# A change to a kernel

A Trainium2 kernel in Tile for eight cores. Each change is traced through the code before it is run; then its result is given, and at the end why.

## The reference

~~~python
import math
import jax, jax.numpy as jnp
from jax import lax
import numpy as np
D_MODEL = 1024
BATCH = 1
SEQ = 1024
DEPTH = 1
CHUNK = 64
HEAD_DIM = 64
N_HEADS_FOX = 8
N_HEADS_CHUNK = 8
WIDTH_FOX = N_HEADS_FOX * HEAD_DIM
WIDTH_CHUNK = N_HEADS_CHUNK * HEAD_DIM
LEFT_CHUNKS = 8
BAND_CHUNKS = LEFT_CHUNKS + 1
REL_CLIP = 128
Q_BLOCK = 128
D_FF = 2816
CONV_WIDTH = 3
LN_EPS = 1e-5
N_MOD = 6
PROJ_SIZES = (WIDTH_FOX, WIDTH_FOX, WIDTH_FOX, N_HEADS_FOX,
              WIDTH_CHUNK, WIDTH_CHUNK, WIDTH_CHUNK, D_MODEL, D_MODEL)
PROJ_COLS = sum(PROJ_SIZES)
kernel_name = "fox_chunkattn_gated_hybrid_deepnorm_adaln"
def _layer_norm(x, gain=None, bias=None):
    xf = x.astype(jnp.float32)
    mu = jnp.mean(xf, axis=-1, keepdims=True)
    var = jnp.mean(jnp.square(xf - mu), axis=-1, keepdims=True)
    y = (xf - mu) * lax.rsqrt(var + LN_EPS)
    if gain is not None:
        y = y * gain.astype(jnp.float32) + bias.astype(jnp.float32)
    return y.astype(x.dtype)
def _forgetting_attention(q, k, v, f_logit):
    b, s, h, dh = q.shape
    n_blk = s // Q_BLOCK
    log_f = jax.nn.log_sigmoid(f_logit.astype(jnp.float32))
    cum = jnp.cumsum(log_f, axis=1).transpose(0, 2, 1)
    scale = 1.0 / math.sqrt(dh)
    k_pos = jnp.arange(s)
    q_blocks = q.reshape(b, n_blk, Q_BLOCK, h, dh).transpose(1, 0, 2, 3, 4)
    cum_blocks = cum.reshape(b, h, n_blk, Q_BLOCK).transpose(2, 0, 1, 3)
    neg = jnp.finfo(jnp.float32).min
    def block(args):
        qb, cq, i = args
        q_pos = i * Q_BLOCK + jnp.arange(Q_BLOCK)
        logits = jnp.einsum('bqhd,bkhd->bhqk', qb, k).astype(jnp.float32) * scale
        logits = logits + cq[:, :, :, None] - cum[:, :, None, :]
        mask = k_pos[None, :] <= q_pos[:, None]
        logits = jnp.where(mask[None, None], logits, neg)
        p = jax.nn.softmax(logits, axis=-1).astype(v.dtype)
        return jnp.einsum('bhqk,bkhd->bqhd', p, v)
    out = lax.map(block, (q_blocks, cum_blocks, jnp.arange(n_blk)))
    return out.transpose(1, 0, 2, 3, 4).reshape(b, s, h * dh)
def _chunk_band_attention(q, k, v, rel_table):
    b, s, h, dh = q.shape
    n_c = s // CHUNK
    band = BAND_CHUNKS * CHUNK
    qc = q.reshape(b, n_c, CHUNK, h, dh)
    pad = ((0, 0), (LEFT_CHUNKS, 0), (0, 0), (0, 0), (0, 0))
    kp = jnp.pad(k.reshape(b, n_c, CHUNK, h, dh), pad)
    vp = jnp.pad(v.reshape(b, n_c, CHUNK, h, dh), pad)
    band_idx = jnp.arange(n_c)[:, None] + jnp.arange(BAND_CHUNKS)[None, :]
    kb = kp[:, band_idx].reshape(b, n_c, band, h, dh)
    vb = vp[:, band_idx].reshape(b, n_c, band, h, dh)
    valid = jnp.repeat(band_idx >= LEFT_CHUNKS, CHUNK, axis=1)
    q_off = LEFT_CHUNKS * CHUNK + np.arange(CHUNK)
    rel = np.clip(q_off[:, None] - np.arange(band)[None, :], -REL_CLIP, REL_CLIP) + REL_CLIP
    bias = rel_table[:, rel].astype(jnp.float32)
    scale = 1.0 / math.sqrt(dh)
    logits = jnp.einsum('bcqhd,bckhd->bchqk', qc, kb).astype(jnp.float32) * scale
    logits = logits + bias[None, None]
    logits = jnp.where(valid[None, :, None, None, :], logits, jnp.finfo(jnp.float32).min)
    p = jax.nn.softmax(logits, axis=-1).astype(v.dtype)
    out = jnp.einsum('bchqk,bckhd->bcqhd', p, vb)
    return out.reshape(b, s, h * dh)
def _causal_depthwise_conv(u, w, bias):
    s = u.shape[1]
    up = jnp.pad(u, ((0, 0), (CONV_WIDTH - 1, 0), (0, 0)))
    y = bias
    for j in range(CONV_WIDTH):
        y = y + w[j] * up[:, j:j + s]
    return y
def setup_float32(seed: int = 0) -> dict:
    key = jax.random.key(0)
    ks = jax.random.split(key, 20)
    beta = (8.0 * DEPTH) ** -0.25
    f32 = jnp.float32
    nrm = lambda k, shape: jax.random.normal(k, shape, f32)
    col_scale = np.concatenate([
        np.ones(2 * WIDTH_FOX), beta * np.ones(WIDTH_FOX), 0.5 * np.ones(N_HEADS_FOX),
        np.ones(2 * WIDTH_CHUNK), beta * np.ones(WIDTH_CHUNK), np.ones(2 * D_MODEL)]).astype(np.float32)
    w_in = nrm(ks[2], (DEPTH, D_MODEL, PROJ_COLS)) * (D_MODEL ** -0.5) * jnp.asarray(col_scale)
    b_f = jnp.linspace(1.0, 5.0, N_HEADS_FOX, dtype=f32)[None, :] + 0.1 * nrm(ks[3], (DEPTH, N_HEADS_FOX))
    rel_bias = 0.5 * nrm(ks[4], (DEPTH, N_HEADS_CHUNK, 2 * REL_CLIP + 1))
    w_br_fox = nrm(ks[5], (DEPTH, WIDTH_FOX, D_MODEL)) * WIDTH_FOX ** -0.5
    w_br_chunk = nrm(ks[6], (DEPTH, WIDTH_CHUNK, D_MODEL)) * WIDTH_CHUNK ** -0.5
    w_out = nrm(ks[7], (DEPTH, D_MODEL, D_MODEL)) * (D_MODEL ** -0.5) * beta
    w_up = nrm(ks[8], (DEPTH, D_MODEL, 2 * D_FF)) * D_MODEL ** -0.5
    conv_w = 0.3 * nrm(ks[9], (DEPTH, CONV_WIDTH, 2 * D_FF)) + jnp.array([0.0, 0.0, 1.0], f32)[None, :, None]
    conv_b = 0.01 * nrm(ks[10], (DEPTH, 2 * D_FF))
    w_down = nrm(ks[11], (DEPTH, D_FF, D_MODEL)) * (D_FF ** -0.5) * beta
    w_ada = 0.2 * nrm(ks[12], (DEPTH, D_MODEL, N_MOD * D_MODEL)) * D_MODEL ** -0.5
    b_ada = 0.01 * nrm(ks[13], (DEPTH, N_MOD * D_MODEL))
    ln1_g = 1.0 + 0.05 * nrm(ks[14], (DEPTH, D_MODEL))
    ln1_b = 0.01 * nrm(ks[15], (DEPTH, D_MODEL))
    ln2_g = 1.0 + 0.05 * nrm(ks[16], (DEPTH, D_MODEL))
    ln2_b = 0.01 * nrm(ks[17], (DEPTH, D_MODEL))
    x = nrm(ks[0], (BATCH, SEQ, D_MODEL))
    c = nrm(ks[1], (BATCH, D_MODEL))
    return {"x": x, "c": c, "w_in": w_in, "b_f": b_f, "rel_bias": rel_bias,
            "w_br_fox": w_br_fox, "w_br_chunk": w_br_chunk, "w_out": w_out,
            "w_up": w_up, "conv_w": conv_w, "conv_b": conv_b, "w_down": w_down,
            "w_ada": w_ada, "b_ada": b_ada, "ln1_g": ln1_g, "ln1_b": ln1_b,
            "ln2_g": ln2_g, "ln2_b": ln2_b}
def reference_float32(x, c, w_in, b_f, rel_bias, w_br_fox, w_br_chunk, w_out, w_up, conv_w,
              conv_b, w_down, w_ada, b_ada, ln1_g, ln1_b, ln2_g, ln2_b):
    alpha = (2.0 * DEPTH) ** 0.25
    b, s, _ = x.shape
    split_points = list(np.cumsum(PROJ_SIZES)[:-1])
    cond = jax.nn.silu(c)
    for l in range(DEPTH):
        mod = cond @ w_ada[l] + b_ada[l]
        sh1, sc1, g1, sh2, sc2, g2 = jnp.split(mod[:, None, :], N_MOD, axis=-1)
        h = _layer_norm(x) * (1.0 + sc1) + sh1
        proj = h @ w_in[l]
        q_a, k_a, v_a, f_a, q_c, k_c, v_c, gate_a, gate_c = jnp.split(proj, split_points, axis=-1)
        heads_a = lambda t: t.reshape(b, s, N_HEADS_FOX, HEAD_DIM)
        heads_c = lambda t: t.reshape(b, s, N_HEADS_CHUNK, HEAD_DIM)
        o_a = _forgetting_attention(heads_a(q_a), heads_a(k_a), heads_a(v_a), f_a + b_f[l])
        o_c = _chunk_band_attention(heads_c(q_c), heads_c(k_c), heads_c(v_c), rel_bias[l])
        merged = (jax.nn.sigmoid(gate_a) * (o_a @ w_br_fox[l])
                  + jax.nn.sigmoid(gate_c) * (o_c @ w_br_chunk[l]))
        mix = merged @ w_out[l]
        x = _layer_norm(alpha * x + (1.0 + g1) * mix, ln1_g[l], ln1_b[l])
        h = _layer_norm(x) * (1.0 + sc2) + sh2
        u = _causal_depthwise_conv(h @ w_up[l], conv_w[l], conv_b[l])
        a, val = jnp.split(u, 2, axis=-1)
        y = (jax.nn.silu(a) * val) @ w_down[l]
        x = _layer_norm(alpha * x + (1.0 + g2) * y, ln2_g[l], ln2_b[l])
    return x
_drawn_inputs = setup_float32
def setup_float32(seed=0):
    import zlib
    import numpy as np
    out = dict(_drawn_inputs(seed))
    spreads = {}
    factors = {'rel_bias': 6.987, 'conv_b': 8.0, 'b_ada': 6.538, 'ln1_b': 5.338, 'ln2_b': 5.76}
    for name, (base, spread) in spreads.items():
        noise = np.random.default_rng([zlib.crc32(name.encode()), seed]).standard_normal(out[name].shape)
        drawn = base * np.exp(spread * noise) if base else spread * noise
        out[name] = __import__('jax').numpy.asarray(drawn.astype(out[name].dtype))
    for name, factor in factors.items():
        out[name] = (out[name] * factor).astype(out[name].dtype)
    return out
def setup_inputs():
    return {k: jnp.asarray(v).astype(jnp.bfloat16) for k, v in setup_float32(0).items()}
def reference(**inputs):
    out = reference_float32(**{k: v.astype(jnp.float32) for k, v in inputs.items()})
    return jax.tree.map(lambda v: v.astype(jnp.bfloat16), out)
~~~

## The kernel

This version passes the check below. Lines that stand in the diff are not repeated here, as marked.

~~~python
import math
from contextlib import ExitStack
import concourse.bass as bass
import concourse.tile as tile
from concourse import mybir
from concourse.replica_groups import get_cc_xor_peer_info
BF = mybir.dt.bfloat16
F32 = mybir.dt.float32
AF = mybir.ActivationFunctionType
OP = mybir.AluOpType
AX = mybir.AxisListType
ET = mybir.EngineType
RG = [list(range(8))]
ALL = ("core_a", "core_b", "hbm")
ALPHA = 2.0 ** 0.25
EPS = 1e-5
NEG = -1.0e30
SYNC = mybir.DependencyInfo(mybir.DependencyClass.Sync, mybir.DependencyReason.DATA)
def input_shard_spec():
    return {
        "x": (None, ALL, None),
        "c": (None, ALL),
        "w_ada": (None, ALL, None),
        "rel_bias": (None, ALL, None),
        "b_f": (None, ALL),
    }
def kernel(tc, ins, outs):
    with ExitStack() as ctx:
        _body(tc, ins, outs, ctx)
def _body(tc, ins, outs, ctx):
    nc = tc.nc
    V, A, G, T, SP = nc.vector, nc.scalar, nc.gpsimd, nc.tensor, nc.sync
    pid = SP.partition_id()
    w_in = ins["w_in"][0].rearrange("(k p) c -> p k c", p=128)
    w_up = ins["w_up"][0].rearrange("(k p) c -> p k c", p=128)
    ctx.enter_context(tc.manual_schedule(engines={ET.PE, ET.SP}))
    cst = ctx.enter_context(tc.sbuf_pool(name="cst", bufs=1))
    dr = ctx.enter_context(tc.tile_pool(name="dr", bufs=1, space=bass.MemoryType.DRAM))
    wk = ctx.enter_context(tc.sbuf_pool(name="wk", bufs=2))
    def tl(shape, dt, name):
        return cst.tile(shape, dt, name=name)
    def after(inst, dep, why="order"):
        tc.add_manual_dep(inst.ins, dep.ins.name, SYNC, reason=why)
    modE = tl([128, 8, 16], F32, "modE")
    modL = tl([128, 8, 32], F32, "modL")
# ... lines 46 to 56 stand in the diff
    A.dma_start(out=wada[:, 0:2048], in_=ins["w_ada"][0][:, 0:2048])
    bada = tl([48, 128], BF, "bada")
    A.dma_start(out=bada[:], in_=ins["b_ada"][0].rearrange("(j p) -> j p", p=128))
    W1 = tl([128, 8, 128], BF, "W1")
    W2 = tl([128, 8, 128], BF, "W2")
    W3 = tl([128, 8, 129], BF, "W3")
    WG = tl([128, 8, 2, 128], BF, "WG")
    SP.dma_start(out=W1[:, :, 0:64], in_=w_in[:, :, bass.ds(pid * 64, 64)])
# ... lines 65 to 70 stand in the diff
    T4 = tl([128, 128], BF, "T4")
    U = tl([128, 128], F32, "U")
    one32 = tl([128, 128], F32, "one32")
    onebf = tl([128, 128], BF, "onebf")
    half = tl([128, 1], F32, "half")
    def aff(t, cmp, base, fill, pat, cm):
        G.affine_select(out=t[:], in_=t[:], compare_op=cmp, fill=fill, base=base, pattern=pat, channel_multiplier=cm)
    V.memset(ident[:], 0.0)
    aff(ident, OP.not_equal, 0, 1.0, [[-1, 128]], 1)
    V.memset(half[:], -0.5)
    V.memset(J[:], 0.0)
    V.memset(Mst[:], 0.0)
    V.memset(T4[:], 0.0)
    V.memset(T4[0:64, 64:128], NEG)
# ... lines 85 to 99 stand in the diff
        for i, s in enumerate(srcs):
            V.bn_stats(st[:, i, :], s)
# ... lines 102 to 108 stand in the diff
        n = cc.remote_dma_broadcast_einops(out_ap, in_ap, remote_sem=s, **kw)
        cc.wait_inc(s, n, acquire=[out_ap])
    psctx = ExitStack()
# ... lines 112 to 117 stand in the diff
    th = wk.tile([128, 1], F32, name="th_c")
    A.activation(th[:], c_sb[:], AF.Tanh, scale=0.5)
# ... lines 120 to 213 stand in the diff
    mt = wk.tile([128, 16], F32, name="mtE")
    V.tensor_reduce(out=mt[:], in_=modE[:].rearrange("p r j -> p j r"), axis=AX.X, op=OP.add)
    V.tensor_tensor(out=mod[:, 0:16], in0=mt[:], in1=bT[:, 0:16], op=OP.add)
    h1T = tl([128, 8192], BF, "bigA").rearrange("p (k t) -> p k t", k=8)
    psq = [bank(i) for i in range(4)]
    for j in range(4):
        for kk in range(2):
            k = 2 * j + kk
            V.tensor_scalar(h1T[:, k, :].rearrange("p (r t) -> p r t", r=8), ev1[j][:, :, kk, :],
                            mod[:, 8 + k:9 + k], mod[:, k:k + 1], OP.mult, OP.add)
            for w, W in enumerate((W2, W1)):
                for hf in range(2):
                    T.matmul(psq[2 * w + hf][:], lhsT=W[:, k, :], rhs=h1T[:, k, hf * 512:(hf + 1) * 512],
                             start=k == 0, stop=k == 7)
    for w in range(2):
        QT, KT = ((QTc, KTn), (QTa, KTa))[w]
        for hf in range(2):
            s = slice(hf * 512, hf * 512 + 512)
            p = psq[2 * w + hf]
            A.mul(QT[0:64, s], p[0:64, :], 0.125)
# ... lines 234 to 241 stand in the diff
        for i in range(n):
            t = t0 + i
            for k in range(8):
                T.matmul(pv[:, i, :], lhsT=h1T[:, k, t * 128:(t + 1) * 128], rhs=W3[:, k, :],
                         start=k == 0, stop=k == 7)
# ... lines 247 to 257 stand in the diff
        fa = wk.tile([128, 8], F32, name="fa")
        V.scalar_tensor_tensor(fa[:], fl[:], -1.0, fl[:], OP.mult, OP.max)
        fe = wk.tile([128, 8], F32, name="fe")
        A.activation(fe[:], fa[:], AF.Exp, scale=-1.0)
        fn = wk.tile([128, 8], F32, name="fn")
        A.activation(fn[:], fe[:], AF.Ln, bias=1.0)
        ls = wk.tile([128, 8], F32, name="ls")
        V.scalar_tensor_tensor(ls[:], fl[:], 0.0, fn[:], OP.min, OP.subtract)
        return ls
    ls = cum_scalar()
    def cum_mm():
        pc = bank(6, (128, 8))
        T.matmul(pc[:], lhsT=U[:], rhs=ls[:], start=True, stop=False)
        for t in range(7):
            T.matmul(pc[:, t + 1:8], lhsT=one32[:], rhs=ls[:, t:t + 1].broadcast_to([128, 7 - t]),
                     start=False, stop=t == 6)
        ncum = wk.tile([128, 8], F32, name="ncum")
        V.tensor_scalar(ncum[:], pc[:], -1.0, None, OP.mult)
        V.tensor_copy(hml[:, :, 64], ncum[:])
        r1 = wk.tile([128, 8], F32, name="r1")
        V.tensor_tensor(out=r1[:], in0=ncum[:], in1=hml[:, :, 64], op=OP.subtract)
        V.tensor_copy(hml[:, :, 65], r1[:])
        V.tensor_tensor(out=hml[:, :, 66], in0=r1[:], in1=hml[:, :, 65], op=OP.subtract)
    def cum_rows():
        for hf in range(2):
            pr = bank(6)
# ... lines 284 to 290 stand in the diff
    g1b = tl([128, 1024], BF, "g1b")
    g2b = tl([128, 1024], BF, "g2b")
    cw = tl([128, 6, 4], F32, "cw")
    PJ = [(0, 128), (128, 128), (256, 96)]
    def gate_half(g, hf):
        box = {}
        def mm(k):
            if k == 0:
                box["p"] = bank(6)
            T.matmul(box["p"][:], lhsT=WG[:, k, g, :], rhs=h1T[:, k, hf * 512:(hf + 1) * 512], start=k == 0, stop=k == 7)
            if k == 7:
                A.activation(tg[:, g, hf * 512:(hf + 1) * 512], box["p"][:], AF.Tanh, scale=0.5)
                if g == 1 and hf == 1:
                    send(tgr[:], tg[:].rearrange("p g (s t) -> p g s t", s=8), rearrange="R p g S t -> S p R g t")
        return [lambda k=k: mm(k) for k in range(8)]
    def mod_late():
        mt2 = wk.tile([128, 32], F32, name="mtL")
        V.tensor_reduce(out=mt2[:], in_=modL[:].rearrange("p r j -> p j r"), axis=AX.X, op=OP.add)
        V.tensor_tensor(out=mod[:, 16:48], in0=mt2[:], in1=bT[:, 16:48], op=OP.add)
        V.tensor_scalar(mod[:, 32:40], mod[:, 32:40], 1.0, None, OP.add)
    def colscale(o, dst, hf):
        gs = wk.tile([128, 4], F32, name="gs")
        V.tensor_scalar(gs[:], mod[:, o + 4 * hf:o + 4 * hf + 4], 1.0, 0.5 / ALPHA, OP.add, OP.mult)
        pgb = bank(6)
        for i in range(4):
            dg = wk.tile([128, 128], BF, name="dg", bufs=4)
            V.tensor_scalar(dg[:], ident[:], gs[:, i:i + 1], None, OP.mult)
            T.matmul(pgb[:, i * 128:(i + 1) * 128], lhsT=onebf[:], rhs=dg[:], start=True, stop=True)
        A.copy(dst[:, hf * 512:(hf + 1) * 512], pgb[:])
        if dst is g1b:
            s = slice(hf * 512, hf * 512 + 512)
            for k in range(8):
                e = G if k % 2 else V
                e.tensor_tensor(out=wo[:, k, s], in0=wo[:, k, s], in1=g1b[:, s], op=OP.mult)
    def convw():
        pcw = bank(6, (128, 6, 4), BF)
        for h in range(2):
# ... lines 328 to 356 stand in the diff
        while fill and n > 0:
            w, f = fill.pop(0)
            f()
            n -= w
    items = [(1, i) for i in range(8)] + [(0, i) for i in range(8)]
    st = {}
    rot = [0]
    def s1(n):
        head, i = items[n]
        qs = slice(i * 128, (i + 1) * 128)
        kt0 = 0 if head == 0 else max(0, i - 4)
        nk = i + 1 - kt0
        mz = mzs[n % 4]
        parts = [(0, nk)] if nk <= 4 else [(0, 4), (4, nk)]
        mx = wk.tile([128, 2], F32, name="mx", bufs=4) if len(parts) == 2 else None
        for pi, (a, b) in enumerate(parts):
            pS = bank(rot[0] % 3)
# ... lines 374 to 380 stand in the diff
                for kt in range(kt0 + a, kt0 + b):
# ... lines 382 to 388 stand in the diff
                    elif dl == 4:
                        T.matmul(pS[:, cs], lhsT=T4[:], rhs=ident[:], start=False, stop=True)
            dst = mz[:, 96:97] if mx is None else mx[:, pi:pi + 1]
            V.tensor_reduce(out=dst, in_=pS[:, 0:(b - a) * 128], axis=AX.X, op=OP.max, negate=True)
        if mx is not None:
            V.tensor_tensor(out=mz[:, 96:97], in0=mx[:, 0:1], in1=mx[:, 1:2], op=OP.min)
    def s2(n):
        head, i = items[n]
        qs = slice(i * 128, (i + 1) * 128)
        pr = bank(7, (128, 128))
        T.matmul(pr[0:97, :], lhsT=mzs[n % 4][:], rhs=ident[:], start=True, stop=True)
        A.copy((QTc if head else QTa)[96:97, qs], pr[96:97, :])
    def s3(n):
        head, i = items[n]
        qs = slice(i * 128, (i + 1) * 128)
        kt0 = 0 if head == 0 else max(0, i - 4)
        nk = i + 1 - kt0
        P = atp.tile([128, 8, 128], BF, name="P", bufs=3)
        st[n] = P
        for c0 in range(0, nk, 4):
            c1 = min(nk, c0 + 4)
            st["t"] = st.get("t", 0) + 1
            pT = bank(3 + st["t"] % 2)
            for jj in range(c0, c1):
                kt = kt0 + jj
                dl = i - kt
# ... lines 415 to 426 stand in the diff
                        T.matmul(pT[:, cs], lhsT=ident[:], rhs=T4[:], start=False, stop=True)
            A.activation(P[:, c0:c1, :], pT[:, 0:(c1 - c0) * 128].rearrange("p (a b) -> p a b", b=128), AF.Exp)
    def s4(n):
        head, i = items[n]
        kt0 = 0 if head == 0 else max(0, i - 4)
# ... lines 432 to 450 stand in the diff
            s1(n)
        filler(2)
        if 0 <= n - 1 < N:
            s2(n - 1)
        if 0 <= n - 2 < N:
            s3(n - 2)
        filler(1 if n < N else 2)
        if 0 <= n - 3 < N:
            s4(n - 3)
    while fill:
        filler(1)
    atctx.close()
    ffp = ctx.enter_context(tc.sbuf_pool(name="ffp", bufs=1))
    x1 = tl([128, 1024], BF, "x1")
    mine2 = tl([128, 8, 128], BF, "mine1")
# ... lines 466 to 473 stand in the diff
        ma = wk.tile([128, 4, 128], BF, name="ma")
        gate2 = V.scalar_tensor_tensor(ma[:], tgr[:, c4, 0, :], 1.0, p[:], OP.add, OP.mult)
        V.tensor_tensor(out=mT[:, c4, :], in0=ma[:], in1=mcb[:, c4, :], op=OP.add)
        if hf == 0:
            wu = tl([128, 6144], BF, "bigB")[:, 0:5632].rearrange("p (k h c) -> p k h c", k=8, h=2)
            wd_src = ins["w_down"][0].rearrange("(r q) c -> q r c", q=352)
            wd = [None] * 3
            def load_wd(j):
                o, n = PJ[j]
                wd[j] = tl([128, 8192], BF, ("bigA", "wd1", "wd2")[j]).rearrange("p (k c) -> p k c", k=8)
                ds = []
                for q in range(4):
                    ds.append(SP.dma_start(out=wd[j][0:n, 2 * q:2 * q + 2, :], in_=wd_src[o:o + n, 2 * q:2 * q + 2, :]))
                return ds[0]
            for h in range(2):
                d = SP.dma_start(out=wu[:, :, h, :], in_=w_up[:, :, bass.ds(pid * 352 + h * 2816, 352)])
# ... lines 490 to 516 stand in the diff
    gate3 = None
    for h in range(2):
        pt2 = bank(4 + h, (128, 4, 128), BF)
        for k in range(4):
            T.transpose(out=pt2[:, k, :], in_=xn2[:, (4 * h + k) * 128:(4 * h + k + 1) * 128], identity=ident[:])
        for k in range(4):
            kk = 4 * h + k
            if k % 2 == 0:
                V.tensor_scalar(mine2[:, kk, :], pt2[:, k, :], mod[:, 32 + kk:33 + kk], mod[:, 24 + kk:25 + kk], OP.mult, OP.add)
            else:
                gate3 = A.activation(mine2[:, kk, :], pt2[:, k, :], AF.Identity, scale=mod[:, 32 + kk:33 + kk], bias=mod[:, 24 + kk:25 + kk])
# ... lines 528 to 533 stand in the diff
    for n in ("ln2_g", "ln2_b"):
        SP.dma_start(out=lng[n][:], in_=ins[n].broadcast_to([128, 1024]))
    psctx.close()
    ps5 = ctx.enter_context(tc.psum_pool(name="ps5", bufs=2))
    for j, (o, n) in enumerate(PJ):
        u = []
        pss = [ps5.tile([128, 1024], F32, name=f"pu{h}") for h in range(2)]
        def up(h, k, hf):
            T.matmul(pss[h][0:n, hf * 512:(hf + 1) * 512], lhsT=wu[:, k, h, o:o + n],
                     rhs=ev2[k // 2][:, hf * 4:hf * 4 + 4, k % 2, :],
                     start=k == 0, stop=k == 7)
        if j == 0:
            for k in range(8):
                for h in range(2):
                    for hf in range(2):
                        up(h, k, hf)
        else:
            for h in range(2):
                for hf in range(2):
                    for k in range(8):
                        up(h, k, hf)
        if n < 128:
            gT = ffp.tile([128, 1024], BF, name="gT", bufs=2)
            V.memset(gT[n:128, :], 0.0)
        else:
            gT = ffp.tile([128, 1024], BF, name="gT", bufs=2)
        for h in range(2):
            p = pss[h]
            cj = 3 * h + j
            t0 = ffp.tile([128, 1024], F32, name="t0", bufs=2)
            A.activation(t0[0:n, :], p[0:n, :], AF.Identity, scale=cw[0:n, cj, 2:3], bias=cw[0:n, cj, 3:4])
            V.scalar_tensor_tensor(t0[0:n, 1:1024], p[0:n, 0:1023], cw[0:n, cj, 1:2], t0[0:n, 1:1024], OP.mult, OP.add)
            ub = ffp.tile([128, 1024], BF, name=f"ub{h}", bufs=2)
            V.scalar_tensor_tensor(ub[0:n, 2:1024], p[0:n, 0:1022], cw[0:n, cj, 0:1], t0[0:n, 2:1024], OP.mult, OP.add)
            V.tensor_copy(ub[0:n, 0:2], t0[0:n, 0:2])
            u.append(ub)
        tha = ffp.tile([128, 1024], BF, name="tha", bufs=1)
        A.activation(tha[0:n, :], u[0][0:n, :], AF.Tanh, scale=0.5)
        sa = ffp.tile([128, 1024], BF, name="sa", bufs=1)
        V.scalar_tensor_tensor(sa[0:n, :], tha[0:n, :], 1.0, u[0][0:n, :], OP.add, OP.mult)
        V.tensor_tensor(out=gT[0:n, :], in0=sa[0:n, :], in1=u[1][0:n, :], op=OP.mult)
        send(gr[j][:], gT[:].rearrange("p (s t) -> p s t", s=8), rearrange="R p S t -> S p R t")
    xo = tl([128, 1024], BF, "xo")
    py = ps5.tile([128, 1024], F32, name="pu0")
    for j, (o, n) in enumerate(PJ):
        for r in range(8):
            for h in range(2):
                T.matmul(py[:, h * 512:(h + 1) * 512], lhsT=gr[j][0:n, r, :], rhs=wd[j][0:n, r, h * 512:(h + 1) * 512],
                         start=j == 0 and r == 0, stop=j == 2 and r == 7)
    z2 = ffp.tile([128, 1024], F32, name="t0", bufs=2)
    for h in range(2):
        s = slice(h * 512, (h + 1) * 512)
# ... lines 586 to 606 stand in the diff
~~~

## The check

Each version is built for the chip and then run in the instruction-level simulator with its race detector on. The run must end, and the outputs must be finite and agree with the reference within bounds. A version can fail by a data race, a semaphore race, a deadlock, NaN or inf, wrong values, a read of memory that it has not written, or a refusal by the build. The simulator fills memory that was never written with NaN and refuses most reads of bytes that still belong to an earlier tile. Tile gives a tile its slot at its first write; tiles of one tag take their slots in the order in which the code first writes them, while other ready work may be reordered; a deadlock over slots is found when the kernel is built.

## Change 1, to the kernel above

~~~diff
--- before.py
+++ after.py
@@ -46,11 +46,19 @@
     ev1 = [tl([128, 8, 2, 128], BF, f"ev1_{j}") for j in range(4)]
     ev2 = ev1
     tgr = tl([128, 8, 2, 128], BF, "tgr")
-    oTr = [tl([128, 8, 128], BF, f"oTr{h}") for h in range(2)]
+    oTr = [tl([128, 8, 64], BF, f"oTr{h}") for h in range(2)]
     gr = [tl([128, 8, 128], BF, f"gr{j}") for j in range(3)]
     shared = [modE, modL, tgr] + oTr + ev1 + gr
     x_sb = tl([128, 1024], BF, "x_sb")
     SP.dma_start(out=x_sb[:], in_=ins["x"][0])
+    H0 = tl([128, 128], BF, "H0")
+    H1 = tl([128, 128], BF, "H1")
+    crow = tl([65, 1], BF, "crow")
+    ext = dr.tile([256], BF, name="ext")
+    rel = ins["rel_bias"][0, 0]
+    erow = tl([1, 256], BF, "erow")
+    SP.dma_start(out=erow[:, 0:128], in_=ins["rel_bias"][0, :, 129:257])
+    SP.dma_start(out=crow[64:65, :], in_=ins["rel_bias"][0, :, 256:257])
     c_sb = tl([128, 1], BF, "c_sb")
     A.dma_start(out=c_sb[:], in_=ins["c"].rearrange("o p -> p o"))
     wada = tl([128, 6144], BF, "bigB")
@@ -65,6 +73,13 @@
     SP.dma_start(out=W1[:, :, 64:128], in_=w_in[:, :, bass.ds(pid * 64 + 512, 64)])
     SP.dma_start(out=W2[:, :, 0:64], in_=w_in[:, :, bass.ds(pid * 64 + 1544, 64)])
     SP.dma_start(out=W2[:, :, 64:128], in_=w_in[:, :, bass.ds(pid * 64 + 2056, 64)])
+    V.tensor_copy(erow[:, 128:256], erow[:, 127:128].broadcast_to([1, 128]))
+    SP.dma_start(out=ext[:].rearrange("(o f) -> o f", o=1), in_=erow[:])
+    SP.dma_start(out=H0[:], in_=bass.AP(rel.tensor, rel.offset + 1, [[1, 128], [1, 128]]))
+    bf_sb = tl([128, 1], BF, "bf_sb")
+    SP.dma_start(out=bf_sb[:], in_=ins["b_f"].broadcast_to([128, 1]))
+    extap = ext[:]
+    SP.dma_start(out=H1[:], in_=bass.AP(extap.tensor, extap.offset, [[1, 128], [1, 128]]))
     ident = tl([128, 128], BF, "ident")
     J = tl([128, 128], BF, "J")
     Mst = tl([128, 128], BF, "Mst")
@@ -85,15 +100,12 @@
     V.memset(U[:], 1.0)
     V.memset(one32[:], 1.0)
     V.memset(onebf[:], 1.0)
-    def rstd_of(mv, scale2, nm):
+    rs_i = [None]
+    def rstd_of(mv, eps, nm):
         ve = wk.tile([128, 1], F32, name="ve_" + nm)
-        V.tensor_scalar(ve[:], mv[:, 1:2], scale2, EPS, OP.mult, OP.add)
+        V.tensor_scalar(ve[:], mv[:, 1:2], eps, None, OP.add)
         rs = wk.tile([128, 1], F32, name="rs_" + nm)
-        G.tensor_tensor(out=rs[:], in0=ve[:], in1=half[:], op=OP.pow)
-        if scale2 != 1.0:
-            rs2 = wk.tile([128, 1], F32, name="rs2_" + nm)
-            V.tensor_scalar(rs2[:], rs[:], math.sqrt(scale2), None, OP.mult)
-            return rs2
+        rs_i[0] = G.tensor_tensor(out=rs[:], in0=ve[:], in1=half[:], op=OP.pow)
         return rs
     def stats(srcs, nm):
         st = wk.tile([128, len(srcs), 6], F32, name="st_" + nm)
@@ -102,7 +114,7 @@
         mv = wk.tile([128, 2], F32, name="mv_" + nm)
         V.bn_aggr(mv[:], st[:])
         return mv
-    cc = ctx.enter_context(tc.collective(replica_groups=RG, shared_outs=[t[:] for t in shared], sems=17))
+    cc = ctx.enter_context(tc.collective(replica_groups=RG, shared_outs=[t[:] for t in shared], sems=23))
     sems = list(cc.sems)
     def send(out_ap, in_ap, **kw):
         s = sems.pop(0)
@@ -112,6 +124,14 @@
     ps = psctx.enter_context(tc.psum_pool(name="ps", bufs=1))
     def bank(b, shape=(128, 512), dt=F32):
         return ps.tile(list(shape), dt, name=f"b{b}")
+    wz = tl([128, 512], BF, "wz")
+    V.memset(wz[:], 0.0)
+    def warm(n, dep=None, b=7):
+        w = bank(b)
+        for i in range(n):
+            m = T.matmul(w[:], lhsT=wz[:, 0:128], rhs=wz[:], start=True, stop=True)
+            if i == 0 and dep is not None:
+                after(m, dep)
     modm = tl([128, 48], F32, "modm")
     bT = tl([128, 48], F32, "bT")
     mod = tl([128, 48], F32, "mod")
@@ -120,94 +140,65 @@
     cond = tl([128, 1], BF, "cond")
     V.scalar_tensor_tensor(cond[:], th[:], 1.0, c_sb[:], OP.add, OP.mult)
     mv = stats([x_sb[:, 0:512], x_sb[:, 512:1024]], "x")
-    rs = rstd_of(mv, 1.0, "x")
+    rs = rstd_of(mv, EPS, "x")
     xn = tl([128, 1024], BF, "xn")
-    V.tensor_scalar(xn[:], x_sb[:], mv[:, 0:1], rs[:], OP.subtract, OP.mult)
     mine1 = tl([128, 8, 128], BF, "mine1")
-    pm = bank(6, (128, 48))
-    def modE_part():
-        for j in range(16):
-            T.matmul(pm[:, j:j + 1], lhsT=wada[:, j * 128:(j + 1) * 128], rhs=cond[:], start=True, stop=True)
-        A.mul(modm[:, 0:16], pm[:, 0:16], 0.5)
-        send(modE[:], modm[:, 0:16], repeat="R p j -> S p R j")
+    warm(14)
+    for h in range(2):
+        V.tensor_scalar(xn[:, h * 512:(h + 1) * 512], x_sb[:, h * 512:(h + 1) * 512], mv[:, 0:1], rs[:], OP.subtract, OP.mult)
     gate1 = None
-    for h in range(2):
-        pt = bank(4 + h, (128, 4, 128), BF)
-        for k in range(4):
-            T.transpose(out=pt[:, k, :], in_=xn[:, (4 * h + k) * 128:(4 * h + k + 1) * 128], identity=ident[:])
-        for q in range(2):
-            j = 2 * h + q
-            if q == 0:
-                V.tensor_copy(mine1[:, 2 * j:2 * j + 2, :], pt[:, 0:2, :])
-            else:
-                gate1 = A.copy(mine1[:, 2 * j:2 * j + 2, :], pt[:, 2:4, :])
-            send(ev1[j][:], mine1[:, 2 * j:2 * j + 2, :], repeat="R p k t -> S p R k t")
-        if h == 0:
-            modE_part()
-    d = SP.dma_start(out=W3[:, :, 0:64], in_=w_in[:, :, bass.ds(pid * 64 + 1024, 64)])
+    for j in range(4):
+        pt = bank(j, (128, 2, 128), BF)
+        for k in range(2):
+            T.transpose(out=pt[:, k, :], in_=xn[:, (2 * j + k) * 128:(2 * j + k + 1) * 128], identity=ident[:])
+        if j % 2 == 0:
+            V.tensor_copy(mine1[:, 2 * j:2 * j + 2, :], pt[:])
+        else:
+            gate1 = A.copy(mine1[:, 2 * j:2 * j + 2, :], pt[:])
+        send(ev1[j][:], mine1[:, 2 * j:2 * j + 2, :], repeat="R p k t -> S p R k t")
+        if j == 0:
+            pm = bank(6, (128, 48))
+            for i in range(16):
+                T.matmul(pm[:, i:i + 1], lhsT=wada[:, i * 128:(i + 1) * 128], rhs=cond[:], start=True, stop=True)
+            A.mul(modm[:, 0:16], pm[:, 0:16], 0.5)
+            send(modE[:], modm[:, 0:16], repeat="R p j -> S p R j")
+    warm(8)
+    d = SP.dma_start(out=wada[:, 2048:6144], in_=ins["w_ada"][0][:, 2048:6144])
     after(d, gate1)
+    SP.dma_start(out=W3[:, :, 0:64], in_=w_in[:, :, bass.ds(pid * 64 + 1024, 64)])
     SP.dma_start(out=W3[:, :, 64:128], in_=w_in[:, :, bass.ds(pid * 64 + 2568, 64)])
     SP.dma_start(out=W3[:, :, 128:129], in_=w_in[:, :, bass.ds(pid + 1536, 1)])
-    bf_sb = tl([128, 1], BF, "bf_sb")
-    SP.dma_start(out=bf_sb[:], in_=ins["b_f"].broadcast_to([128, 1]))
-    H0 = tl([128, 128], BF, "H0")
-    H1 = tl([128, 128], BF, "H1")
-    crow = tl([65, 1], BF, "crow")
-    ext = dr.tile([256], BF, name="ext")
-    rel = ins["rel_bias"][0, 0]
-    erow = tl([1, 256], BF, "erow")
-    SP.dma_start(out=erow[:, 0:128], in_=ins["rel_bias"][0, :, 129:257])
-    SP.dma_start(out=crow[64:65, :], in_=ins["rel_bias"][0, :, 256:257])
-    SP.dma_start(out=H0[:], in_=bass.AP(rel.tensor, rel.offset + 1, [[1, 128], [1, 128]]))
-    SP.dma_start(out=wada[:, 2048:6144], in_=ins["w_ada"][0][:, 2048:6144])
-    V.tensor_copy(erow[:, 128:256], erow[:, 127:128].broadcast_to([1, 128]))
-    SP.dma_start(out=ext[:].rearrange("(o f) -> o f", o=1), in_=erow[:])
     SP.dma_start(out=WG[:, :, 0, :], in_=w_in[:, :, bass.ds(pid * 128 + 3080, 128)])
-    extap = ext[:]
-    SP.dma_start(out=H1[:], in_=bass.AP(extap.tensor, extap.offset, [[1, 128], [1, 128]]))
     SP.dma_start(out=WG[:, :, 1, :], in_=w_in[:, :, bass.ds(pid * 128 + 4104, 128)])
-    cwr = tl([4, 2, 352], BF, "cwr")
-    for h in range(2):
-        SP.dma_start(out=cwr[0:3, h, :], in_=ins["conv_w"][0][:, bass.ds(pid * 352 + h * 2816, 352)])
-        SP.dma_start(out=cwr[3:4, h, :], in_=ins["conv_b"][:, bass.ds(pid * 352 + h * 2816, 352)])
-    wbr = [tl([128, 4, 1024], BF, f"wbr{h}") for h in range(2)]
-    wo = tl([128, 8, 1024], BF, "wo")
-    wo_src = ins["w_out"][0].rearrange("(k p) c -> p k c", p=128)
-    for q in range(4):
-        SP.dma_start(out=wo[:, 2 * q:2 * q + 2, :], in_=wo_src[:, 2 * q:2 * q + 2, :])
-    for h, n in ((1, "w_br_chunk"), (0, "w_br_fox")):
-        src = ins[n][0].rearrange("(k p) c -> p k c", p=128)
-        for q in range(2):
-            SP.dma_start(out=wbr[h][:, 2 * q:2 * q + 2, :], in_=src[:, 2 * q:2 * q + 2, :])
-    lng = {}
-    for n in ("ln1_g", "ln1_b", "ln2_g", "ln2_b"):
-        lng[n] = tl([128, 1024], BF, n)
-    for n in ("ln1_g", "ln1_b"):
-        SP.dma_start(out=lng[n][:], in_=ins[n].broadcast_to([128, 1024]))
     aff(J, OP.not_equal, -127, 1.0, [[1, 128]], 1)
     aff(Mst, OP.is_ge, 0, NEG, [[1, 128]], -1)
     aff(U, OP.is_ge, 0, 0.0, [[1, 128]], -1)
     atctx = ExitStack()
     atp = atctx.enter_context(tc.sbuf_pool(name="atp", bufs=1))
-    QTa = atp.tile([97, 1024], BF, name="QTa")
-    KTa = atp.tile([97, 1024], BF, name="KTa")
-    QTc = atp.tile([97, 1024], BF, name="QTc")
-    KTn = atp.tile([97, 1024], BF, name="KTn")
-    KTf = atp.tile([97, 1024], BF, name="KTf")
-    VA = [atp.tile([128, 8, 128], BF, name=f"V{h}") for h in range(2)]
+    QTa = atp.tile([128, 1024], BF, name="QTa")
+    KTa = atp.tile([128, 1024], BF, name="KTa")
+    QTc = atp.tile([128, 1024], BF, name="QTc")
+    KTn = atp.tile([128, 1024], BF, name="KTn")
+    KTf = atp.tile([128, 1024], BF, name="KTf")
+    VA = [atp.tile([128, 8, 65], BF, name=f"V{h}") for h in range(2)]
     hml = tl([128, 8, 67], BF, "hml")
     mzs = [tl([128, 97], BF, f"mz{i}") for i in range(4)]
-    for q in (QTc, QTa):
-        V.memset(q[64:96, :], 1.0)
+    ONE2 = 1.0019378662109375
+    def late_set(ap, val):
+        after(V.memset(ap, val), gate1)
+    for q, n in ((QTc, 65), (QTa, 67)):
+        late_set(q[64:128, :], 0.0)
+        late_set(q[64:n, :].bitcast(F32), ONE2)
     for k in (KTn, KTf, KTa):
-        V.memset(k[64:96, :], 0.0)
-        V.memset(k[96:97, :], 1.0)
+        late_set(k[64:128, :], 0.0)
+        late_set(k[96:97, :].bitcast(F32), ONE2)
     for v in VA:
-        V.memset(v[:, :, 64:128], 1.0)
-    V.memset(hml[:], 0.0)
+        late_set(v[:, :, 64:65], 1.0)
+    late_set(hml[:], 0.0)
     for m in mzs:
-        V.memset(m[:], 0.0)
-    pb = bank(7, (128, 48), BF)
+        late_set(m[:], 0.0)
+    late_set(H0[0:64, 0:64], NEG)
+    pb = bank(5, (128, 48), BF)
     T.transpose(out=pb[:], in_=bada[:], identity=ident[0:48, 0:48])
     V.tensor_copy(bT[:], pb[:])
     V.tensor_scalar(bT[:, 8:16], bT[:, 8:16], 1.0, None, OP.add)
@@ -234,8 +225,32 @@
             V.tensor_copy(KT[0:64, s], p[64:128, :])
             if w == 0:
                 V.tensor_copy(KTf[0:64, s], KTn[0:64, s])
-    V.memset(H0[0:64, 0:64], NEG)
     V.tensor_copy(KTf[64:65, :], crow[64:65, :].broadcast_to([1, 1024]))
+    pm2 = bank(6, (128, 32))
+    for j in range(16, 48):
+        T.matmul(pm2[:, j - 16:j - 15], lhsT=wada[:, j * 128:(j + 1) * 128], rhs=cond[:], start=True, stop=True)
+    gate0 = V.tensor_scalar(modm[:, 16:48], pm2[:], 0.5, None, OP.mult)
+    send(modL[:], modm[:, 16:48], repeat="R p j -> S p R j")
+    cwr = tl([4, 2, 352], BF, "cwr")
+    for h in range(2):
+        d = SP.dma_start(out=cwr[0:3, h, :], in_=ins["conv_w"][0][:, bass.ds(pid * 352 + h * 2816, 352)])
+        if h == 0:
+            after(d, gate0)
+        SP.dma_start(out=cwr[3:4, h, :], in_=ins["conv_b"][:, bass.ds(pid * 352 + h * 2816, 352)])
+    wbr = [tl([128, 4, 1024], BF, f"wbr{h}") for h in range(2)]
+    wo = tl([128, 8, 1024], BF, "wo")
+    wo_src = ins["w_out"][0].rearrange("(k p) c -> p k c", p=128)
+    for q in range(4):
+        SP.dma_start(out=wo[:, 2 * q:2 * q + 2, :], in_=wo_src[:, 2 * q:2 * q + 2, :])
+    for h, n in ((1, "w_br_chunk"), (0, "w_br_fox")):
+        src = ins[n][0].rearrange("(k p) c -> p k c", p=128)
+        for q in range(2):
+            SP.dma_start(out=wbr[h][:, 2 * q:2 * q + 2, :], in_=src[:, 2 * q:2 * q + 2, :])
+    lng = {}
+    for n in ("ln1_g", "ln1_b", "ln2_g", "ln2_b"):
+        lng[n] = tl([128, 1024], BF, n)
+    for n in ("ln1_g", "ln1_b"):
+        SP.dma_start(out=lng[n][:], in_=ins[n].broadcast_to([128, 1024]))
     fcol = tl([128, 8], F32, "fcol")
     for g, (t0, n) in enumerate(((0, 3), (3, 3), (6, 2))):
         pv = bank(4 + g % 2, (128, 3, 129))
@@ -247,11 +262,6 @@
         V.tensor_copy(fcol[:, t0:t0 + n], pv[:, 0:n, 128])
         V.tensor_copy(VA[1][:, t0:t0 + n, 0:64], pv[:, 0:n, 64:128])
         A.copy(VA[0][:, t0:t0 + n, 0:64], pv[:, 0:n, 0:64])
-    pm2 = bank(6, (128, 32))
-    for j in range(16, 48):
-        T.matmul(pm2[:, j - 16:j - 15], lhsT=wada[:, j * 128:(j + 1) * 128], rhs=cond[:], start=True, stop=True)
-    V.tensor_scalar(modm[:, 16:48], pm2[:], 0.5, None, OP.mult)
-    send(modL[:], modm[:, 16:48], repeat="R p j -> S p R j")
     def cum_scalar():
         fl = wk.tile([128, 8], F32, name="fl")
         V.tensor_scalar(fl[:], fcol[:], bf_sb[:], None, OP.add)
@@ -284,7 +294,7 @@
             for i in range(4):
                 T.matmul(pr[0:67, i * 128:(i + 1) * 128], lhsT=hml[:, hf * 4 + i, :], rhs=ident[:], start=True, stop=True)
             A.copy(KTa[64:67, hf * 512:(hf + 1) * 512], pr[64:67, :])
-    oT = [atp.tile([64, 1024], BF, name=f"oT{h}") for h in range(2)]
+    oT = [atp.tile([128, 8, 64], BF, name=f"oT{h}") for h in range(2)]
     tg = tl([128, 2, 1024], BF, "tg")
     mT = tl([128, 8, 128], BF, "mT")
     mcb = tl([128, 8, 128], BF, "mcb")
@@ -328,29 +338,32 @@
             for j, (o, n) in enumerate(PJ):
                 T.transpose(out=pcw[0:n, 3 * h + j, :], in_=cwr[:, h, o:o + n], identity=ident[0:4, 0:4])
                 V.tensor_copy(cw[0:n, 3 * h + j, :], pcw[0:n, 3 * h + j, :])
-    def pack(h):
-        V.tensor_copy(oTr[h][64:128, 0:8:2, :], oTr[h][0:64, 1:8:2, :])
+    oTk = [tl([128, 4, 128], BF, f"oTk{h}") for h in range(2)]
+    def pack(h, b):
+        p = bank(b, (128, 4, 128), BF)
+        for kt in range(4):
+            T.transpose(out=p[:, kt, :], in_=oTr[h][:, 2 * kt:2 * kt + 2, :].rearrange("p r d -> p (r d)"), identity=ident[:])
+        V.tensor_copy(oTk[h][:, 0:2, :], p[:, 0:2, :])
+        A.copy(oTk[h][:, 2:4, :], p[:, 2:4, :])
     def br_mm(h, hf, b):
         p = bank(b, (128, 4, 128))
         for ct in range(4):
             cs = slice((hf * 4 + ct) * 128, (hf * 4 + ct + 1) * 128)
             for kt in range(4):
-                T.matmul(p[:, ct, :], lhsT=wbr[h][:, kt, cs], rhs=oTr[h][:, 2 * kt, :], start=kt == 0, stop=kt == 3)
+                T.matmul(p[:, ct, :], lhsT=wbr[h][:, kt, cs], rhs=oTk[h][:, kt, :], start=kt == 0, stop=kt == 3)
         return p
     def br_chunk(hf):
         if hf == 0:
-            pack(1)
+            pack(1, 6)
         p = br_mm(1, hf, 6)
         c4 = slice(hf * 4, hf * 4 + 4)
         V.scalar_tensor_tensor(mcb[:, c4, :], tgr[:, c4, 1, :], 1.0, p[:], OP.add, OP.mult)
-    fill = []
-    fill += [(1, lambda: None)] * 4
-    fill += [(3, cum_mm), (3, cum_rows)]
-    for f in gate_half(0, 0) + gate_half(0, 1):
-        fill.append((1, f))
-    fill += [(1, mod_late), (2, lambda: colscale(16, g1b, 0)), (2, lambda: colscale(16, g1b, 1))]
-    for f in gate_half(1, 0) + gate_half(1, 1):
-        fill.append((1, f))
+    def gate_fill(g, hf):
+        return [(1, f) for f in gate_half(g, hf)]
+    fill = gate_fill(0, 0)
+    fill += [(2, cum_mm), (1, mod_late), (2, cum_rows)]
+    fill += [(2, lambda: colscale(16, g1b, 0)), (2, lambda: colscale(16, g1b, 1))]
+    fill += gate_fill(0, 1) + gate_fill(1, 0) + gate_fill(1, 1)
     fill += [(2, lambda: colscale(40, g2b, 0)), (2, lambda: colscale(40, g2b, 1)), (1, convw)]
     fill += [(4, lambda: br_chunk(0)), (4, lambda: br_chunk(1))]
     def filler(n):
@@ -374,7 +387,7 @@
             rot[0] += 1
             if head == 0:
                 last = b == nk
-                T.matmul(pS[:, 0:(b - a) * 128], lhsT=QTa[0:67, qs], rhs=KTa[0:67, a * 128:b * 128], start=True, stop=not last)
+                T.matmul(pS[:, 0:(b - a) * 128], lhsT=QTa[:, qs], rhs=KTa[:, a * 128:b * 128], start=True, stop=not last)
                 if last:
                     T.matmul(pS[:, (b - a - 1) * 128:(b - a) * 128], lhsT=Mst[:], rhs=ident[:], start=False, stop=True)
             else:
@@ -382,7 +395,7 @@
                     dl = i - kt
                     cs = slice((kt - kt0 - a) * 128, (kt - kt0 - a + 1) * 128)
                     KT = KTn if dl < 2 else KTf
-                    T.matmul(pS[:, cs], lhsT=QTc[0:65, qs], rhs=KT[0:65, kt * 128:(kt + 1) * 128],
+                    T.matmul(pS[:, cs], lhsT=QTc[:, qs], rhs=KT[:, kt * 128:(kt + 1) * 128],
                              start=True, stop=dl in (2, 3))
                     if dl < 2:
                         T.matmul(pS[:, cs], lhsT=(H0 if dl == 0 else H1)[:], rhs=J[:], start=False, stop=True)
@@ -415,12 +428,12 @@
                 cs = slice((jj - c0) * 128, (jj - c0 + 1) * 128)
                 ks = slice(kt * 128, (kt + 1) * 128)
                 if head == 0:
-                    T.matmul(pT[:, cs], lhsT=KTa[0:97, ks], rhs=QTa[0:97, qs], start=True, stop=dl != 0)
+                    T.matmul(pT[:, cs], lhsT=KTa[:, ks], rhs=QTa[:, qs], start=True, stop=dl != 0)
                     if dl == 0:
                         T.matmul(pT[:, cs], lhsT=ident[:], rhs=Mst[:], start=False, stop=True)
                 else:
                     KT = KTn if dl < 2 else KTf
-                    T.matmul(pT[:, cs], lhsT=KT[0:97, ks], rhs=QTc[0:97, qs], start=True, stop=dl in (2, 3))
+                    T.matmul(pT[:, cs], lhsT=KT[:, ks], rhs=QTc[:, qs], start=True, stop=dl in (2, 3))
                     if dl < 2:
                         T.matmul(pT[:, cs], lhsT=J[:], rhs=(H0 if dl == 0 else H1)[:], start=False, stop=True)
                     elif dl == 4:
@@ -432,19 +445,18 @@
         nk = i + 1 - kt0
         if i % 4 == 0:
             st["po"] = bank(5)
-        po = st["po"]
+        po = st["po"][:, 0:260].rearrange("p (t c) -> p t c", c=65)
         P = st[n]
         for jj in range(nk):
-            T.matmul(po[:, (i % 4) * 128:(i % 4 + 1) * 128], lhsT=VA[head][:, kt0 + jj, :], rhs=P[:, jj, :],
-                     start=jj == 0, stop=jj == nk - 1)
+            T.matmul(po[:, i % 4, :], lhsT=P[:, jj, :], rhs=VA[head][:, kt0 + jj, :], start=jj == 0, stop=jj == nk - 1)
         if i % 2 == 1:
-            ws = slice((i % 4 - 1) * 128, (i % 4 + 1) * 128)
-            hs = slice((i - 1) * 128, (i + 1) * 128)
-            rc = atp.tile([64, 256], F32, name="rc", bufs=2)
-            V.reciprocal(rc[:], po[64:128, ws])
-            V.tensor_tensor(out=oT[head][:, hs], in0=po[0:64, ws], in1=rc[:], op=OP.mult)
+            w = i % 4 - 1
+            rc = wk.tile([128, 2], F32, name="rc", bufs=2)
+            V.reciprocal(rc[:], po[:, w:w + 2, 64])
+            V.tensor_tensor(out=oT[head][:, i - 1:i + 1, :], in0=po[:, w:w + 2, 0:64],
+                            in1=rc[:].rearrange("p (t o) -> p t o", o=1).broadcast_to([128, 2, 64]), op=OP.mult)
         if i == 7:
-            send(oTr[head][0:64], oT[head][:].rearrange("p (s t) -> p s t", s=8), rearrange="R p S t -> S p R t")
+            send(oTr[head][:], oT[head][:], rearrange="R p S d -> S p R d")
     N = len(items)
     for n in range(N + 3):
         if n < N:
@@ -466,8 +478,8 @@
     pz = [bank(2), bank(3)]
     for h in range(2):
         T.matmul(pz[h][:], lhsT=ident[:], rhs=x_sb[:, h * 512:(h + 1) * 512], start=True, stop=False)
-    pack(0)
-    pas = []
+    warm(5)
+    pack(0, 4)
     for hf in range(2):
         p = br_mm(0, hf, hf)
         c4 = slice(hf * 4, hf * 4 + 4)
@@ -490,27 +502,33 @@
                 if h == 0:
                     after(d, gate2)
             load_wd(0)
-    for k in range(8):
-        for h in range(2):
+    for h in range(2):
+        for k in range(8):
             T.matmul(pz[h][:], lhsT=mT[:, k, :], rhs=wo[:, k, h * 512:(h + 1) * 512], start=False, stop=k == 7)
-    def layer(srcs, g, b, dst, nm):
+    def layer(srcs, g, b, dst, nm, hot=0):
         mv = stats(srcs, nm)
-        rs = rstd_of(mv, ALPHA * ALPHA, nm)
+        rs = rstd_of(mv, EPS / (ALPHA * ALPHA), nm)
         nb = wk.tile([128, 1], F32, name="nb_" + nm)
-        V.scalar_tensor_tensor(nb[:], mv[:, 0:1], -1.0, rs[:], OP.mult, OP.mult)
+        d = V.scalar_tensor_tensor(nb[:], mv[:, 0:1], -1.0, rs[:], OP.mult, OP.mult)
+        if hot:
+            warm(hot, d)
         for h in range(2):
             s = slice(h * 512, (h + 1) * 512)
             xa = wk.tile([128, 512], BF, name="xa_" + nm)
-            if h == 0:
+            if h == 1:
                 A.activation(xa[:], srcs[h], AF.Identity, scale=rs[:], bias=nb[:])
             else:
                 V.tensor_scalar(xa[:], srcs[h], mv[:, 0:1], rs[:], OP.subtract, OP.mult)
             V.tensor_tensor(out=xa[:], in0=xa[:], in1=lng[g][:, s], op=OP.mult)
-            V.tensor_tensor(out=dst[:, s], in0=xa[:], in1=lng[b][:, s], op=OP.add)
-    layer([pz[0][:], pz[1][:]], "ln1_g", "ln1_b", x1, "z1")
+            d = V.tensor_tensor(out=dst[:, s], in0=xa[:], in1=lng[b][:, s], op=OP.add)
+            if hot:
+                warm(hot, d)
+    warm(2)
+    layer([pz[0][:], pz[1][:]], "ln1_g", "ln1_b", x1, "z1", hot=4)
     mv = stats([x1[:, 0:512], x1[:, 512:1024]], "x1")
-    rs = rstd_of(mv, 1.0, "x1")
+    rs = rstd_of(mv, EPS, "x1")
     xn2 = tl([128, 1024], BF, "xn")
+    warm(4, rs_i[0])
     for h in range(2):
         s = slice(h * 512, (h + 1) * 512)
         V.tensor_scalar(xn2[:, s], x1[:, s], mv[:, 0:1], rs[:], OP.subtract, OP.mult)
@@ -528,6 +546,7 @@
             if kk % 2 == 1:
                 j = kk // 2
                 send(ev2[j][:], mine2[:, 2 * j:2 * j + 2, :], repeat="R p k t -> S p R k t")
+    warm(8)
     d = load_wd(1)
     after(d, gate3)
     load_wd(2)
@@ -586,21 +605,17 @@
         V.tensor_tensor(out=z2[:, s], in0=py[:, s], in1=g2b[:, s], op=OP.mult)
         V.tensor_tensor(out=z2[:, s], in0=z2[:, s], in1=x1[:, s], op=OP.add)
     layer([z2[:, 0:512], z2[:, 512:1024]], "ln2_g", "ln2_b", xo, "z2")
-    osem = sems.pop(0)
     outr = [ev1[r // 2][:].rearrange("p r k t -> p (r k t)")[:, (r % 2) * 1024:(r % 2 + 1) * 1024] for r in range(8)]
     oview = outs[0][0].rearrange("(r p) f -> p r f", p=128)
     for arm in tc.SwitchCoreId([ET.Pool, ET.SP]):
         r = arm.logical % 8
         if r:
             peer = get_cc_xor_peer_info(arm.logical, r, node_id_4=arm.node_id_4)
-            cc.remote_dma(outr[r], xo[:], remote_sem=osem, pid=peer.peer_pid,
+            cc.remote_dma(outr[r], xo[:], remote_sem=sems[r - 1], pid=peer.peer_pid,
                           routing_id=peer.peer_routing_id, dma_engine_mask=peer.peer_dma_mask)
         else:
             SP.dma_start(out=oview[:, 0, :], in_=xo[:])
-            total = 0
-            for q in range(1, 8):
+            for q in (1, 2, 3, 4, 5, 6, 7):
                 peer = get_cc_xor_peer_info(arm.logical ^ q, q, node_id_4=arm.node_id_4)
-                total += bin(peer.peer_dma_mask).count("1")
-            cc.wait_inc(osem, total, acquire=outr[1:])
-            for q in range(1, 8):
+                cc.wait_inc(sems[q - 1], bin(peer.peer_dma_mask).count("1"), acquire=[outr[q]])
                 SP.dma_start(out=oview[:, q, :], in_=outr[q])
~~~

### Trace

1. Hunks in order.
 - `oTr` becomes [128,8,64]; the H0/H1/crow/ext/erow tiles and two loads move up.
 - The erow copy and the ext, H0, bf_sb and H1 DMAs move up behind the W2 loads.
 - `rstd_of` takes an eps and drops its rescale; sems go 17 to 23; `wz` and `warm` (bank 7) are added.
 - The LN/transposes/send block is split over banks 0–3, with pm in bank 6. SP loads are reordered.
 - Q/K tiles grow to 128 rows, VA has 65 columns, `late_set` is added, and pb moves to bank 5.
 - The pm2/modL send moves before the V projection, and cwr/wbr/wo/lng loads go behind `gate0`.
 - `oT` becomes [128,8,64]; `pack` transposes into `oTk`; the fill order changes.
 - s1/s3 contract over 128 rows; s4 swaps operands; the tail gets one semaphore per peer.

2. Early loads. SP keeps program order: x, erow, crow, W1, W1, W2, W2, ext, H0, bf_sb, H1. ext reads `erow[:]`, whose columns 128–255 come from `V.tensor_copy(erow[:, 128:256], ...)`, which itself needs only the erow DMA. H1 reads ext after that DMA's tracked write. H0 reads rel elements 1 through 1+127+127=255, inside 257. H1 reads 0–254 of 256. No queue cycle exists.

3. `ONE2` as a bit pattern: two bf16 ones are 0x3F803F80. As fp32 that is 1 + 0x3F80/2^23 = 1 + 16256/8388608 = 1.0019378662109375, which equals the constant. The bitcast view covers 1024 bf16 as 512 fp32, so each row becomes all ones.

4. Does the 128-row contraction read junk? Rows 0–63 come from the projections. QTa is zeroed on 64–127, then 64–66 get ones; QTc gets a one on row 64. K tiles are zeroed on 64–127, then row 96 is one. KTa rows 64–66 come later from `cum_rows`; KTf row 64 from crow. All 128 rows are written before use.

5. Row 96 now enters s1, where it formerly did not (67 or 65 rows). Is the max then added early? At s1(n), columns `qs` of row 96 still hold zero from the memset: each (head, i) pair occurs once in `items`, and s2(n) writes that column block only after s1(n). So 0·1 is added. In s3 the block holds the negated max, times one. The logits match the old ones. QTa rows 67–95 are zero against zero.

6. When does KTa get its cumulative rows? fill begins with 8 gate pieces, then weights 2, 1, 2, ending at 13. Fillers give 2+1 per trip, so cum_rows is issued by about trip 4. The first head-0 s1 is at n=8, item (0,0). In time.

7. `late_set` adds a dependency on gate1, the ACT copy for j=3. That copy needs the transposes, xn and PE's earlier warm(14), none of which needs a late-set tile. V is not in the manual set, so its memsets can follow the mine1 copies. H0's block memset follows its DMA as a tracked overlap. No cycle.

8. Warm matmuls write bank 7 through a new tile each call, never read. wz is memset first. s2 also uses tag b7; slot order follows code order, and ACT's copy releases before the next writer. The dependencies given are V or Pool instructions that need no later PE result, so PE waiting on them cannot close a loop. `hot` is 0 for z2, after `psctx.close()`.

9. Front block: pt for j=0..3 in banks 0–3, [128,2,128] bf16; psq reuses those banks after the copies. pm in bank 6 is evacuated by ACT before pm2. pb in bank 5 is copied out before pv uses bank 5 at g=1. modE is still sent before mod is formed.

10. pm2 before the V projection: it needs wada[2048:6144], whose SP DMA waits on gate1 and stands ahead of everything behind gate0. cwr waits on gate0, the pm2 evacuation. PE needs W3, queued before that wait; wo, wbr and cwr are read only in fillers or later. No cycle.

11. s4: lhsT is P [key, q], rhs is VA [key, 65], so out is [q, 65], with column 64 the sum of P. po spans 260 of 512 floats in bank 5. Could `start=jj == 0` damage a neighbour? The Trainium skill's PSUM page says the first-matmul flag clears written bits over the bank but not data. Groups i%4 = 0,1,2,3 run one after another, so a finished group loses nothing. At i=1, reciprocal reads po[:,0:2,64] and the product writes oT[:,0:2,:]; at i=7, w=2 and tiles 6–7. Broadcast rc is [128,2,64]. VectorE has one PSUM input there.

12. Exchange layout: oT is (p, S, d), oTr is (p, R, d): core S receives its 128 tokens from head R. `pack` for kt flattens heads 2kt, 2kt+1 to 128 columns and transposes to (r d) by token. That matches wbr rows kt·128 onward. The four transposes fill 1 KiB of bank 6 or 4; both evacuations precede br_mm's reads. br_chunk comes after weight 46, near n=15; oTr[1] is sent at n=10 and tgr near n=13, on every core alike.

13. LN scale: old rs was α·(α²v+ε)^(-1/2), which equals (v+ε/α²)^(-1/2), the new form. ln over x and x1 keeps EPS. Swapping the engine per half is only placement.

14. Semaphores: sends are ev1 4, modE, modL, tgr, oTr 2, ev2 4, gr 3 = 16; 7 remain, indices 0–6, and 16+7=23. Core r raises sems[r-1]; core 0 waits on sems[q-1] for one peer's mask count, then DMAs that outr. No two senders share a semaphore. Remote writes over ev1 need core 0's gr[2], sent after its last up matmuls fed gT, so reads of ev2 are done.

15. Space: oTr, oT, VA and rc shrink; wz adds 1 KiB and oTk 2 KiB. Net is a reduction. `pas` has no printed use left.

16. Weighing: layouts, constants, counts and orders all close. The riskiest new access is the full-height read of row 96 in s1, closed by `late_set(q[64:128, :], 0.0)` and the once-only use of each `qs`. A smaller uncertainty is how the builder treats the extra dependencies on V and PE. The forecast is that the check is passed.

Verdict before the run: it passes the check (chance of passing: 80 in 100).

### Result

The version passed the check.

## Why change 1 passed

A near version gave wrong values:

~~~text
AssertionError: relative error 1.029017e-01 > 2e-2
assert 0.1029016561266337 < 0.02
~~~

From that version to this one:

~~~diff
--- before.py
+++ after.py
@@ -184,5 +184,5 @@
     hml = tl([128, 8, 67], BF, "hml")
     mzs = [tl([128, 97], BF, f"mz{i}") for i in range(4)]
-    ONE2 = 1.00195693969726562
+    ONE2 = 1.0019378662109375
     def late_set(ap, val):
         after(V.memset(ap, val), gate1)
~~~

The most fragile point is a bit pattern. `late_set(q[64:n, :].bitcast(F32), ONE2)` and `late_set(k[96:97, :].bitcast(F32), ONE2)` write two bf16 elements with each fp32 value, so `ONE2` must be 0x3F803F80. The code's `1.0019378662109375` is 1 + 16256/2^23, and 16256 is 0x3F80. Both halves are therefore bf16 1.0.

The near version had `1.00195693969726562`, which is 1 + 16416/2^23, and 16416 is 0x4020. The word becomes 0x3F804020: one half is 1.0, the other 2.5, likely the even columns. That multiplies three things by 2.5 on every second column. They are the cumulative terms through QTa rows 64 to 66, the far relative bias through QTc row 64, and the negated maximum through row 96 of the K tiles. In the last case alternate keys get a different shift, so softmax no longer cancels it. All values stay finite, which fits `relative error 1.029017e-01 > 2e-2`.

The rule, one word filling two elements, comes from the code and its arithmetic. The added row 96 in s1 is kept harmless by `late_set(q[64:128, :], 0.0)` and by `s2` writing each `qs` block after its `s1`.

On a chip. No chip run of this version is shown, and a pass in the simulator leaves that open.

The trace in hindsight. Step 3 decided it: it recomputed 1 + 16256/2^23 and matched `ONE2`, the very constant that the near version got wrong. Step 16 ranked the row 96 read in s1 as riskier, though the known failure lay at step 3. The recounts hold: 16 sends plus 7 gives 23, and the fill weights before `br_chunk` sum to 46. The pass settles the doubt left in step 16 about the extra dependencies on V and PE, and the slot order of the warm tiles in step 8. In step 14, "core 0 waits" is really a declaration that holds core 0's later reads of `outr[q]`.

To carry over. When a change fills bf16 rows through an fp32 bitcast, recompute the constant's 32-bit pattern and check both 16-bit halves, then list every row that the fill feeds.
